# Output projection: channel groups re-dealt over the four PSUM banks, with new hand-offs between PE and DVE

A Trainium2 kernel in raw Bass, reviewed for correctness before it was run.

## The reference

~~~python
import math
import jax, jax.numpy as jnp
from jax import lax
import numpy as np
D_MODEL = 1024
BATCH = 1
SEQ = 256
DEPTH = 1
POOL_WIDTH = D_MODEL // 2
POOL_WINDOWS = (2, 4, 8, 16)
N_POOL_GROUPS = 4
POOL_GROUP = POOL_WIDTH // N_POOL_GROUPS
HEAD_DIM = 64
N_Q_HEADS = (D_MODEL // 2) // HEAD_DIM
N_KV_HEADS = N_Q_HEADS // 4
Q_PER_KV = N_Q_HEADS // N_KV_HEADS
ATTN_WIDTH = N_Q_HEADS * HEAD_DIM
KV_WIDTH = N_KV_HEADS * HEAD_DIM
WINDOW = 128
BLOCK = 128
N_BUCKETS = 32
MAX_DISTANCE = 128
N_EXPERTS = 32
TOP_K = 4
D_FF = D_MODEL
SWIGLU_LIMIT = 7.0
SWIGLU_ALPHA = 1.702
RMS_EPS = 1e-5
IN_WIDTH = POOL_WIDTH + ATTN_WIDTH + 2 * KV_WIDTH + 2 * D_MODEL
SPLITS = (POOL_WIDTH,
          POOL_WIDTH + ATTN_WIDTH,
          POOL_WIDTH + ATTN_WIDTH + KV_WIDTH,
          POOL_WIDTH + ATTN_WIDTH + 2 * KV_WIDTH,
          POOL_WIDTH + ATTN_WIDTH + 2 * KV_WIDTH + D_MODEL)
kernel_name = "hybrid_pool_swa_sink_moe"
def rmsnorm(x, g):
    xf = x.astype(jnp.float32)
    y = xf * lax.rsqrt(jnp.mean(xf * xf, axis=-1, keepdims=True) + RMS_EPS)
    return (y * g.astype(jnp.float32)).astype(x.dtype)
def t5_bucket(dist):
    max_exact = N_BUCKETS // 2
    d = np.maximum(dist, 1).astype(np.float32)
    large = max_exact + (np.log(d / max_exact) / math.log(MAX_DISTANCE / max_exact)
                         * (N_BUCKETS - max_exact)).astype(np.int32)
    large = np.minimum(large, N_BUCKETS - 1)
    return np.where(dist < max_exact, dist, large).astype(np.int32)
def multiscale_pool(u, pool_w, pool_scale):
    B, S, _ = u.shape
    ug = u.reshape(B, S, N_POOL_GROUPS, POOL_GROUP).astype(jnp.float32)
    cs = jnp.cumsum(ug, axis=1)
    cs0 = jnp.pad(cs, ((0, 0), (1, 0), (0, 0), (0, 0)))
    pos = jnp.arange(1, S + 1, dtype=jnp.float32)
    means = []
    for g, w in enumerate(POOL_WINDOWS):
        lo = jnp.pad(cs0[:, :S + 1 - w, g], ((0, 0), (w - 1, 0), (0, 0)))
        cnt = jnp.minimum(pos, float(w))[None, :, None]
        means.append((cs[:, :, g] - lo) / cnt)
    z = (jnp.stack(means, axis=2) - ug).astype(u.dtype)
    z = jnp.einsum('bsgc,gcd->bsgd', z, pool_w)
    return z.reshape(B, S, POOL_WIDTH) * pool_scale
def sliding_window_attention(q, k, v, sinks, rel_bias):
    B, S, _ = q.shape
    nb = S // BLOCK
    qb = q.reshape(B, nb, BLOCK, N_KV_HEADS, Q_PER_KV, HEAD_DIM)
    k4 = k.reshape(B, S, N_KV_HEADS, HEAD_DIM)
    v4 = v.reshape(B, S, N_KV_HEADS, HEAD_DIM)
    pad = ((0, 0), (BLOCK, 0), (0, 0), (0, 0))
    kp, vp = jnp.pad(k4, pad), jnp.pad(v4, pad)
    blk = (B, nb, BLOCK, N_KV_HEADS, HEAD_DIM)
    kb = jnp.concatenate([kp[:, :S].reshape(blk), k4.reshape(blk)], axis=2)
    vb = jnp.concatenate([vp[:, :S].reshape(blk), v4.reshape(blk)], axis=2)
    qi = np.arange(BLOCK)[:, None]
    kj = np.arange(2 * BLOCK)[None, :]
    dist = BLOCK + qi - kj
    in_band = (dist >= 0) & (dist < WINDOW)
    bucket = t5_bucket(np.clip(dist, 0, None))
    bias = jnp.transpose(rel_bias[bucket].astype(jnp.float32), (2, 0, 1))
    bias = bias.reshape(N_KV_HEADS, Q_PER_KV, BLOCK, 2 * BLOCK)
    kpos = (np.arange(nb)[:, None, None] - 1) * BLOCK + kj[None]
    mask = in_band[None] & (kpos >= 0)
    scores = jnp.einsum('bnqhgd,bnkhd->bnhgqk', qb, kb,
                        preferred_element_type=jnp.float32) * (HEAD_DIM ** -0.5)
    scores = jnp.where(mask[None, :, None, None], scores + bias[None, None], -1e30)
    sink = jnp.broadcast_to(sinks.astype(jnp.float32).reshape(1, 1, N_KV_HEADS, Q_PER_KV, 1, 1),
                            scores.shape[:-1] + (1,))
    probs = jax.nn.softmax(jnp.concatenate([scores, sink], axis=-1), axis=-1)[..., :-1]
    out = jnp.einsum('bnhgqk,bnkhd->bnqhgd', probs.astype(v.dtype), vb)
    return out.reshape(B, S, ATTN_WIDTH)
def clamped_swiglu(hu):
    glu, lin = hu[..., ::2], hu[..., 1::2]
    glu = jnp.minimum(glu, SWIGLU_LIMIT)
    lin = jnp.clip(lin, -SWIGLU_LIMIT, SWIGLU_LIMIT)
    return glu * jax.nn.sigmoid(SWIGLU_ALPHA * glu) * (lin + 1.0)
def moe(h, w_router, b_router, w_up, b_up, w_down, b_down):
    B, S, D = h.shape
    t = h.reshape(-1, D)
    logits = (t @ w_router + b_router).astype(jnp.float32)
    top_vals, top_idx = lax.top_k(logits, TOP_K)
    top_w = jax.nn.softmax(top_vals, axis=-1)
    gates = jnp.einsum('tk,tke->te', top_w, jax.nn.one_hot(top_idx, N_EXPERTS, dtype=jnp.float32))
    out = jnp.zeros((t.shape[0], D), jnp.float32)
    for e in range(N_EXPERTS):
        act = clamped_swiglu(t @ w_up[e] + b_up[e])
        out = out + gates[:, e:e + 1] * (act @ w_down[e] + b_down[e]).astype(jnp.float32)
    return out.astype(h.dtype).reshape(B, S, D)
def setup_inputs(seed: int = 0) -> dict:
    key = jax.random.key(seed)
    ks = jax.random.split(key, 20)
    f32 = jnp.float32
    n = lambda k, shape, s: jax.random.normal(k, shape, f32) * s
    return {
        "x": n(ks[0], (BATCH, SEQ, D_MODEL), 1.0),
        "norm1_g": 1.0 + n(ks[1], (DEPTH, D_MODEL), 0.02),
        "w_in": n(ks[2], (DEPTH, D_MODEL, IN_WIDTH), D_MODEL ** -0.5),
        "pool_w": n(ks[3], (DEPTH, N_POOL_GROUPS, POOL_GROUP, POOL_GROUP), POOL_GROUP ** -0.5),
        "pool_scale": 1.0 + n(ks[4], (DEPTH, POOL_WIDTH), 0.02),
        "w_pool_proj": n(ks[5], (DEPTH, POOL_WIDTH, D_MODEL), POOL_WIDTH ** -0.5),
        "sinks": n(ks[6], (DEPTH, N_Q_HEADS), 1.0),
        "w_attn_proj": n(ks[7], (DEPTH, ATTN_WIDTH, D_MODEL), ATTN_WIDTH ** -0.5),
        "w_out": n(ks[8], (DEPTH, D_MODEL, D_MODEL), D_MODEL ** -0.5),
        "norm2_g": 1.0 + n(ks[9], (DEPTH, D_MODEL), 0.02),
        "w_router": n(ks[10], (DEPTH, D_MODEL, N_EXPERTS), D_MODEL ** -0.5),
        "b_router": n(ks[11], (DEPTH, N_EXPERTS), 0.01),
        "w_up": n(ks[12], (DEPTH, N_EXPERTS, D_MODEL, 2 * D_FF), D_MODEL ** -0.5),
        "b_up": n(ks[13], (DEPTH, N_EXPERTS, 2 * D_FF), 0.01),
        "w_down": n(ks[14], (DEPTH, N_EXPERTS, D_FF, D_MODEL), D_FF ** -0.5),
        "b_down": n(ks[15], (DEPTH, N_EXPERTS, D_MODEL), 0.01),
        "rel_bias": n(ks[16], (N_BUCKETS, N_Q_HEADS), 0.5),
        "final_g": 1.0 + n(ks[17], (D_MODEL,), 0.02),
    }
def reference(x, norm1_g, w_in, pool_w, pool_scale, w_pool_proj, sinks, w_attn_proj, w_out,
              norm2_g, w_router, b_router, w_up, b_up, w_down, b_down, rel_bias, final_g):
    for l in range(DEPTH):
        h = rmsnorm(x, norm1_g[l])
        u, q, k, v, g_pool, g_attn = jnp.split(h @ w_in[l], SPLITS, axis=-1)
        y_pool = multiscale_pool(u, pool_w[l], pool_scale[l]) @ w_pool_proj[l]
        y_attn = sliding_window_attention(q, k, v, sinks[l], rel_bias) @ w_attn_proj[l]
        mixed = jax.nn.sigmoid(g_pool) * y_pool + jax.nn.sigmoid(g_attn) * y_attn
        x = x + mixed @ w_out[l]
        x = x + moe(rmsnorm(x, norm2_g[l]), w_router[l], b_router[l], w_up[l], b_up[l],
                    w_down[l], b_down[l])
    return rmsnorm(x, final_g)
_drawn_inputs = setup_inputs
def setup_inputs(seed=0):
    import zlib
    import numpy as np
    out = dict(_drawn_inputs(seed))
    spreads = {}
    factors = {'sinks': 2.829, 'b_up': 8.0, 'b_down': 8.0, 'final_g': 2.871}
    for name, (base, spread) in spreads.items():
        noise = np.random.default_rng([zlib.crc32(name.encode()), seed]).standard_normal(out[name].shape)
        drawn = base * np.exp(spread * noise) if base else spread * noise
        out[name] = __import__('jax').numpy.asarray(drawn.astype(out[name].dtype))
    for name, factor in factors.items():
        out[name] = (out[name] * factor).astype(out[name].dtype)
    return out
~~~

## The kernel before

This version failed with a data race:

~~~text
PsumBankConflict: PSUM bank conflict (core 0): DVE READ(bank3) and the earlier PE WRITE(bank3) both use PSUM bank 3, partitions 0-31, and nothing orders them: the earlier instruction is PE instruction #407 and engine DVE is only synchronized with PE instructions through #403. Two engines may not access one 2048-byte PSUM bank within the same 32-partition quadrant at the same time, reads included and whether or not their bytes overlap (here partitions 0-127 on PE and 0-127 on DVE): the bank is one single-ported RAM per partition and the hardware does not arbitrate. On trn2 the NEFF runs to completion and NRT reports TRAINIUM_NC_ERROR_TYPE_PSUM_COLLISION (NRT_EXEC_COMPLETED_WITH_ERR, code 1004), a colliding read can return corrupted data and a colliding Activation or DVE write is mostly dropped; measured for every pairing of a PE write, an Activation read or write and a DVE read or write in one block, clean across quadrants and across banks. Order the two with a semaphore wait, or put them on different banks. (neuron-cc's scheduler fences such pairs, in a pass concourse does not run; Tile serializes the accesses to each PSUM bank.)
Prior Instruction I-1628 :  PE Matmult out=[dt.float32@bank3_set+256:[[512, 128], [1, 256]]] in=[dt.float32@m_buf_set+1792:[[2048, 128], [1, 256]], dt.float32@ring_set+3073:[[40960, 128], [8, 128]]] start_tensor_calc=False stop_tensor_calc=True tile_size=(128, 128) tile_position=(0, 0)  update:S[unit_done]++1
[cut]
~~~

Parts that the change does not touch are left out, as marked.

~~~python
import math
from contextlib import ExitStack
import numpy as np
import concourse.bass as bass
from concourse import mybir
F32 = mybir.dt.float32
I32 = mybir.dt.int32
ALU = mybir.AluOpType
ACT = mybir.ActivationFunctionType
AX = mybir.AxisListType
P = 128
D = 1024
SEQ = 256
TT = SEQ // P
KD = D // P
POOL_WIDTH = 512
POOL_WINDOWS = (2, 4, 8, 16)
NG = len(POOL_WINDOWS)
PAD = max(POOL_WINDOWS)
HEADS, KV_HEADS, HD = 8, 2, 64
ATTN_WIDTH = HEADS * HD
KW = ATTN_WIDTH // P
WINDOW = 128
N_BUCKETS, MAX_DISTANCE = 32, 128
MASKED = -1e30
E, TOP_K = 32, 4
LIMIT, ALPHA, EPS = 7.0, 1.702, 1e-5
SLOTS = P // 2
PASSES = E // 2
ROUNDS = SEQ // SLOTS - 1
LISTED = 16
NJ, CH = 4, 512
CF = CH // 2
UNRANKED = 1024.0
R = 10
SLOT = KD * CH
LANDED = 16
C_U, C_KV, C_Q, C_GP, W_POOL, C_GPA, W_ATTN, C_GA, C_GA2, W_OUT0, W_OUT1 = range(11)
MIXER_LOADS = 11
W_IN_LOAD = [C_U, C_Q, C_KV, C_GP, C_GPA, C_GA, C_GA2]
GATE_POOL_AT = POOL_WIDTH + ATTN_WIDTH + 2 * KV_HEADS * HD
GATE_ATTN_AT = GATE_POOL_AT + D
KK, MH = 4, 2
UP_LOADS = 2 * KK
LOADS = UP_LOADS + 2 * MH
ALL_LOADS = MIXER_LOADS + PASSES * LOADS
UNITS = ([(f"xT{m}", "act") for m in range(4)]
# ... lines 48 to 58 left out
UNIT = {name: n for n, (name, _) in enumerate(UNITS)}
# ... lines 60 to 73 left out
def hybrid_block_kernel(nc, x, norm1_g, w_in, pool_w, pool_scale, w_pool_proj, sinks, w_attn_proj,
# ... lines 75 to 79 left out
    skew = nc.dram_tensor("skew", [HEADS, 3 * WINDOW], F32, kind="Internal").ap()
    with ExitStack() as ctx:
        def sb(name, shape, dt=F32):
            return ctx.enter_context(nc.sbuf_tensor(name, shape, dt))
        def sem(name):
            return ctx.enter_context(nc.semaphore(name))
        ring = sb("ring", [P, R, SLOT])
        bank = [ctx.enter_context(nc.psum_tensor(f"bank{i}", [P, CH], F32)) for i in range(8)]
# ... lines 88 to 114 left out
        bmap = swi[0:N_BUCKETS + 1, 0:3 * WINDOW]
        x1sq = [swi[:, i * SEQ:(i + 1) * SEQ].rearrange("p (t s) -> p t s", t=TT) for i in range(2)]
        route = swi[:, 0:6 * TT * E].rearrange("p (n t e) -> p n t e", n=6, t=TT)
        above, equal, count_eq, chosen, expd, dist_max = (route[:, n] for n in range(6))
# ... lines 119 to 156 left out
        scores1 = ring[:, 7, 0:2048].rearrange("p (h k) -> p h k", h=HEADS)
        scores0 = ring[:, 7, 2048:3072].rearrange("p (h k) -> p h k", h=HEADS)
        band = ring[:, 8, 0:2048].rearrange("p (h k) -> p h k", h=HEADS)
        xT = ring[:, 8, 2048:4096].rearrange("p (k t) -> p k t", k=KD)
        qT = ring[:, 7, 3072:4096].rearrange("p (k t) -> p k t", k=KW)
        kT = ring[:, 9, 3072:3584].rearrange("p (k t) -> p k t", k=KV_HEADS)
        vv = ring[:, 9, 3584:3840].rearrange("p (t d) -> p t d", t=TT)
        probsT1 = ring[:, 9, 0:2048].rearrange("p (h k q) -> p h k q", h=HEADS, k=2)
        probsT0 = ring[:, 9, 2048:3072].rearrange("p (h q) -> p h q", h=HEADS)
        sums = [ring[:, 9, n * 1088:(n + 1) * 1088].rearrange("p (g t) -> p g t", g=NG) for n in range(2)]
        result = x1r
        fin_slot = ALL_LOADS % R
        fin_g = ring[:, fin_slot, 0:D]
        full = [sem(f"slot{i}_full") for i in range(R)]
        x_loaded = [sem("x0_loaded"), sem("x1_loaded")]
        g1x_loaded, psc_loaded, bias_in_loaded = sem("g1x_loaded"), sem("psc_loaded"), sem("bias_in_loaded")
        pw_loaded, sinks_loaded, router_loaded = sem("pw_loaded"), sem("sinks_loaded"), sem("router_loaded")
        bup_loaded, bdn_loaded, fin_loaded = sem("bup_loaded"), sem("bdn_loaded"), sem("fin_loaded")
        g2x_loaded = sem("g2x_loaded")
        skew_written, band_loaded, stored = sem("skew_written"), sem("band_loaded"), sem("stored")
        consts = sem("consts")
        unit_done = sem("unit_done")
        emptied = {"dve": sem("emptied_by_dve"), "act": sem("emptied_by_act")}
        dve_step, act_step, pool_step = sem("dve_step"), sem("act_step"), sem("pool_step")
        std_ready, rstd_ready = sem("std_ready"), sem("rstd_ready")
        diag_ready, hT_ready, x1r_ready = sem("diag_ready"), sem("hT_ready"), sem("x1r_ready")
        x1_copied = sem("x1_copied")
        xT_moved, w_out0_done, even_done = sem("xT_moved"), sem("w_out0_done"), sem("even_done")
        w_rt_ready, x1T_ready, x1sq_ready, x1sq_done = sem("w_rt_ready"), sem("x1T_ready"), sem("x1sq_ready"), sem("x1sq_done")
        summed = sem("summed")
        z_ready, negmax_ready = sem("z_ready"), sem("negmax_ready")
        exp_ready, probs_ready = sem("exp_ready"), sem("probs_ready")
        sig_ready, mixed_ready = sem("sig_ready"), sem("mixed_ready")
        centred, expd_ready = sem("centred"), sem("expd_ready")
        chosen_ready, gates_ready = sem("chosen_ready"), sem("gates_ready")
        extra_ready = sem("extra_ready")
        up_done, cols_done = sem("up_done"), sem("cols_done")
        glu_ready, lin_ready = sem("glu_ready"), sem("lin_ready")
        sigmoid_ready, gated_ready = sem("sigmoid_ready"), sem("gated_ready")
        hid_ready = sem("hid_ready")
        hidT_done, hidT_copied = sem("hidT_done"), sem("hidT_copied")
        down_done = sem("down_done")
        down0_done = sem("down0_done")
        tail_landed = [sem("tail0_landed"), sem("tail1_landed"), sem("tail2_landed")]
        gate4_ready, gateT_done, gateT_copied = sem("gate4_ready"), sem("gateT_done"), sem("gateT_copied")
        bias_done, bias_added = sem("bias_done"), sem("bias_added")
        y0_copied, y1_copied = sem("y0_copied"), sem("y1_copied")
        ids_ready = sem("ids_ready")
        pick_ready, spread_ready, rows_ready = sem("pick_ready"), sem("spread_ready"), sem("rows_ready")
        gather_done, xg_copied = sem("gather_done"), sem("xg_copied")
        spreadT_done, spreadT_copied = sem("spreadT_done"), sem("spreadT_copied")
        scatter_done = sem("scatter_done")
        added = sem("added")
        result_ready = sem("result_ready")
        def emptied_at(name):
            if name == "rstd_rows":
                return hT_ready, KD
            if name.startswith("outT"):
                return x1T_ready, 2 * int(name[4:]) + 2
            if name in ("back2", "back3"):
                return x1_copied, int(name[4:]) - 1
            n = UNIT[name]
            by = UNITS[n][1]
            return emptied[by], sum(b == by for _, b in UNITS[:n + 1])
        def load_at(n):
            return full[n % R], LANDED * (n // R + 1)
        up_banks, down_banks, turn_bank, gather_bank = bank[0:4], bank[4:6], bank[6], bank[7]
        scatter_banks = [bank[6], bank[7], bank[4], bank[5]]
        def x1_columns(j):
            t, half = j % 2, j // 2
            return acc[:, t, :].rearrange("p (q k) -> p k q", k=KD)[:, 4 * half:4 * half + 4, :]
        def slot_of(load):
            return (MIXER_LOADS + load) % R
        block = ctx.enter_context(nc.Block())
        @block.sync
        def _(sp):
            def load_w_in(n, c):
                wide = min(CH, w_in_d.shape[1] - c * CH)
                sp.dma_start(ring[:, n % R, 0:KD * wide].rearrange("p (k n) -> p k n", k=KD),
                             w_in_d[:, c * CH:c * CH + wide].rearrange("(p k) n -> p k n", p=P)).then_inc(full[n % R], LANDED)
            def load_rows(n, src):
                sp.dma_start(ring[:, n % R, :].rearrange("p (k n) -> p k n", n=D),
                             src.rearrange("(k p) n -> p k n", p=P)).then_inc(full[n % R], LANDED)
            def load_expert(slot, load, pair, split=False):
                dst = ring[:, slot, :]
                if load < UP_LOADS:
# ... lines 243 to 263 left out
            load_rows(W_ATTN, w_attn_proj[0])
            sp.wait_ge(unit_done, UNIT["pool1"] + 1)
            for j in range(NJ):
                sp.dma_start(bup[j * E:(j + 1) * E, :], b_up[0][:, j * CH:(j + 1) * CH]).then_inc(bup_loaded, 16)
            sp.wait_ge(unit_done, UNIT["attn1"] + 1)
            load_w_in(C_GA, W_IN_LOAD.index(C_GA))
            load_w_in(C_GA2, W_IN_LOAD.index(C_GA2))
# ... lines 271 to 285 left out
            for g in range(PASSES):
                for load in range(LOADS):
                    if g == 0 and load < R:
                        sp.wait_ge(unit_done, UNIT[last_use[load]] + 1)
                        if load == 7:
                            sp.wait_ge(xT_moved, 2)
                        if load == 8:
                            sp.wait_ge(w_out0_done, 1)
                    else:
                        wait_freed(g, load)
# ... lines 296 to 318 left out
        def _(pool):
# ... lines 320 to 340 left out
            for step in range(NG):
# ... lines 342 to 346 left out
                nc.gpsimd.tensor_tensor(dst[:, step:NG, PAD:], src[:, step:NG, PAD:],
                                        src[:, step:NG, PAD - far:PAD + SEQ - far], ALU.add).then_inc(summed, 1)
                src = dst
        @block.scalar
        def _(act):
# ... lines 352 to 366 left out
            for m in range(4):
                act.wait_ge(unit_done, UNIT[f"xT{m}"] + 1)
                nc.scalar.copy(xT[:, 2 * m:2 * m + 2, :].rearrange("p k t -> p (k t)"), bank[UNIT[f"xT{m}"] % 8][:, :]).then_inc(emptied["act"], 1)
            act.dma_start(pwt, pool_w[0].rearrange("g c d -> c g d")).then_inc(pw_loaded, 16)
            act.dma_start(snk, sinks[0].partition_broadcast(P)).then_inc(sinks_loaded, 16)
# ... lines 372 to 375 left out
            for i in range(2):
                act.wait_ge(unit_done, UNIT[f"q{i}"] + 1)
                nc.scalar.mul(qT[:, 2 * i:2 * i + 2, :].rearrange("p k (b q) -> p (k b) q", q=P),
                              bank[UNIT[f"q{i}"] % 8][:, :].rearrange("p (b q) -> p b q", q=P)[:, :, ::-1],
                              HD ** -0.5).then_inc(emptied["act"], 1)
            act.wait_ge(psc_loaded, 16)
            for i in range(2):
                act.wait_ge(unit_done, UNIT[f"pool{i}"] + 1)
                for g in (2 * i, 2 * i + 1):
                    ins = nc.scalar.activation(pooledT[:, g, :], bank[UNIT[f"pool{i}"] % 8][:, (g % 2) * SEQ:(g % 2 + 1) * SEQ],
# ... lines 386 to 403 left out
            for i in range(1, 6, 2):
# ... lines 405 to 407 left out
                dst = dst.rearrange("p h k q -> p (h k q)") if i < 4 else dst.rearrange("p h q -> p (h q)")
                nc.scalar.copy(dst, bank[u % 8][:, :]).then_inc(emptied["act"], 1)
            for c in range(KD - 1, 2 * KD):
                gate_sigmoid(c)
            act.wait_ge(unit_done, UNIT[f"gate_attn{KD - 1}"] + 1)
            nc.scalar.copy(x1T[:, KD // 2:KD, :], xT[:, KD // 2:KD, :]).then_inc(xT_moved, 1)
            link(nc.scalar.activation(warm, eps, ACT.Sqrt))
            for c in range(KD):
                act.wait_ge(x1T_ready, c + 1)
                if c >= 2:
                    act.wait_ge(x1sq_done, c - 1)
                nc.scalar.activation(x1sq[c % 2], x1T[:, c, :].rearrange("p (t s) -> p t s", t=TT), ACT.Square).then_inc(x1sq_ready, 1)
            act.wait_ge(unit_done, UNIT["logits"] + 1)
            nc.scalar.activation(std[:, 0:TT], bank[UNIT["logits"] % 8][:, TT * E:TT * E + TT], ACT.Sqrt, bias=eps,
                                 scale=1.0 / D).then_inc(std_ready, TT)
            act.wait_ge(rstd_ready, 2 * TT)
            for j in range(4):
                t, half = j % 2, j // 2
                act.wait_ge(unit_done, UNIT[f"back{j}"] + 1)
                nc.scalar.activation(x1r[:, t, half * CH:(half + 1) * CH], bank[UNIT[f"back{j}"] % 8][:, :], ACT.Copy,
                                     scale=rstd[:, t:t + 1]).then_inc(x1r_ready, 1)
            for j in range(2):
                nc.scalar.copy(x1_columns(j), bank[UNIT[f"back{j}"] % 8][:, :].rearrange("p (k q) -> p k q", k=4)).then_inc(emptied["act"], 1)
            link(nc.scalar.activation(warm, eps, ACT.Exp))
            for j in range(NJ):
# ... lines 433 to 436 left out
            def copy_spreadT(g):
                act.wait_ge(spreadT_done, g + 1)
                nc.scalar.copy(spreadT, down_banks[0][:, 0:SEQ]).then_inc(spreadT_copied, 1)
            def copy_hidT(g, m):
                act.wait_ge(hidT_done, g * MH + (m + 1))
                nc.scalar.copy(hidT[:, 4 * m:4 * m + 4, :].rearrange("p k s -> p (k s)"), turn_bank[:, :]).then_inc(hidT_copied, 1)
            def act_pass(g, first):
                copy_spreadT(g)
                if first:
                    act.wait_ge(gateT_done, 1)
                    nc.scalar.copy(gateT, down_banks[1][:, 0:SEQ]).then_inc(gateT_copied, 1)
                for j in range(NJ):
                    act.wait_ge(glu_ready, g * NJ + (j + 1))
# ... lines 450 to 476 left out
        def _(pe):
# ... lines 478 to 498 left out
            b = begin("bias_rows")
            nc.tensor.matmul(b[0:HEADS, 0:3 * WINDOW], rel, bmap, start=True, stop=True).then_inc(unit_done, 1)
            def chunk(n, wide=CH):
                return ring[:, n % R, 0:KD * wide].rearrange("p (k n) -> p k n", k=KD)
# ... lines 503 to 517 left out
            b = begin("kv")
            project(b[:, 0:SEQ], chunk(C_KV), 0, hT, KD)
            for t in range(TT):
                for k in range(KD):
                    ins = nc.tensor.matmul(b[:, SEQ + t * P:SEQ + (t + 1) * P], hT[:, k, t * P:(t + 1) * P],
                                           chunk(C_KV)[:, k, P:2 * P], start=(k == 0), stop=(k == KD - 1))
            ins.then_inc(unit_done, 1)
            pe.wait_ge(*load_at(C_Q))
            for i in range(2):
                b = begin(f"q{i}")
                for c in (2 * i, 2 * i + 1):
                    ins = project(b[:, (c % 2) * SEQ:(c % 2 + 1) * SEQ], chunk(C_Q), c, hT, KD)
                ins.then_inc(unit_done, 1)
            pe.wait_ge(pw_loaded, 16)
            pe.wait_ge(z_ready, 1)
            for i in range(2):
                b = begin(f"pool{i}")
                for g in (2 * i, 2 * i + 1):
                    ins = nc.tensor.matmul(b[:, (g % 2) * SEQ:(g % 2 + 1) * SEQ], pwt[:, g, :], zT[:, g, :], start=True, stop=True)
                ins.then_inc(unit_done, 1)
            pe.wait_ge(*emptied_at("q1"))
            pe.wait_ge(*emptied_at("kv"))
            for blk, keys, groups in ((1, 2 * WINDOW, ((0, 1, 2, 3), (4, 5, 6, 7))), (0, WINDOW, (tuple(range(8)),))):
                for n, hs in enumerate(groups):
                    bs = [begin(f"scores{blk}_{2 * n + odd}") for odd in range(2)]
                    for at, h in enumerate(hs):
                        lo = HD * (h % 2)
                        ins = nc.tensor.matmul(bs[h % 2][:, (at // 2) * keys:(at // 2 + 1) * keys],
                                               qT[lo:lo + HD, h // 2, blk * P:(blk + 1) * P],
                                               kT[lo:lo + HD, h // 4, 0:keys], start=True, stop=True)
                        if at >= len(hs) - 2:
                            ins.then_inc(unit_done, 1)
            def gated(kind, at, w_load, rhs, channels, rhs_ready):
                for c in channels:
# ... lines 552 to 554 left out
                    b = begin(f"{kind}{c}")
                    project(b[:, 0:SEQ], chunk(n, wide), (at + c * P) % CH // P, hT, KD)
                    if c == 0:
                        pe.wait_ge(*load_at(w_load))
                        pe.wait_ge(*emptied_at(rhs_ready))
                    w = ring[:, w_load % R, :].rearrange("p (k n) -> p k n", n=D)
                    project(b[:, SEQ:2 * SEQ], w, c, rhs, KW).then_inc(unit_done, 1)
            gated("gate_pool", GATE_POOL_AT, W_POOL, pooledT, range(KD - 1), "pool1")
            for i in range(6):
# ... lines 564 to 566 left out
                for n in range(4):
                    if i < 4:
                        src = scores1[:, 2 * i + n // 2, (n % 2) * P:(n % 2 + 1) * P]
                    else:
                        src = scores0[:, 4 * (i - 4) + n, :]
                    ins = nc.tensor.transpose(b[:, n * P:(n + 1) * P], src, ident[:, :])
                ins.then_inc(unit_done, 1)
            gated("gate_pool", GATE_POOL_AT, W_POOL, pooledT, [KD - 1], "pool1")
            for i in range(2):
                b = begin(f"attn{i}")
                if i == 0:
                    pe.wait_ge(*emptied_at("probsT4"))
                    pe.wait_ge(*emptied_at("probsT5"))
                for hp in (2 * i, 2 * i + 1):
                    at = (hp % 2) * SEQ
                    for blk, kt in ((0, 0), (1, 0), (1, 1)):
                        for h in (2 * hp, 2 * hp + 1):
                            lo = HD * (h % 2)
                            rhs = probsT1[:, h, kt, :] if blk else probsT0[:, h, :]
                            ins = nc.tensor.matmul(b[lo:lo + HD, at + blk * P:at + (blk + 1) * P],
                                                   vv[:, kt, HD * (h // 4):HD * (h // 4 + 1)], rhs,
                                                   start=(kt == 0), stop=(blk == kt))
                ins.then_inc(unit_done, 1)
            gated("gate_attn", GATE_ATTN_AT, W_ATTN, attnT, range(KD), "attn1")
            outs = [begin(f"outT{i}") for i in range(4)]
            def out_part(c, k):
                w = ring[:, (W_OUT0 + k // 4) % R, :].rearrange("p (k n) -> p k n", n=D)
                return nc.tensor.matmul(outs[c // 2][:, (c % 2) * SEQ:(c % 2 + 1) * SEQ], w[:, k % 4, c:D:KD], mixedT[:, k, :],
                                        start=(k == 0), stop=(k == KD - 1), skip_group_check=True)
            pe.wait_ge(*load_at(W_OUT0))
            for k in range(4):
                pe.wait_ge(mixed_ready, k + 1)
                for c in range(KD):
                    ins = out_part(c, k)
            ins.then_inc(w_out0_done, 1)
            logit_bank = begin("logits")
            def logits_part(c):
                pe.wait_ge(x1T_ready, c + 1)
                for t in range(TT):
                    nc.tensor.matmul(logit_bank[:, t * E:(t + 1) * E], x1T[:, c, t * P:(t + 1) * P], w_rt[:, c, :],
                                     start=(c == 0), stop=(c == KD - 1), skip_group_check=True)
                pe.wait_ge(x1sq_ready, c + 1)
                for t in range(TT):
                    ins = nc.tensor.matmul(logit_bank[:, TT * E + t:TT * E + t + 1], x1sq[c % 2][:, t, :], ones[:, 0:1],
                                           start=(c == 0), stop=(c == KD - 1), skip_group_check=True)
                return ins
            def turn_back(j, ks):
                t, half = j % 2, j // 2
                for k in ks:
                    ins = nc.tensor.transpose(bank[UNIT[f"back{j}"] % 8][:, k * P:(k + 1) * P],
                                              x1T[:, 4 * half + k, t * P:(t + 1) * P], ident[:, :])
                return ins
            pe.wait_ge(*load_at(W_OUT1))
            pe.wait_ge(mixed_ready, KD)
            for c in range(KD):
                for k in range(4, KD):
                    ins = out_part(c, k)
                ins.then_inc((even_done, unit_done)[c % 2], 1)
                if c == 1:
                    pe.wait_ge(w_rt_ready, 1)
                if c >= 1:
                    logits_part(c - 1).then_inc(x1sq_done, 1)
            begin("back0")
            turn_back(0, range(3))
            logits_part(KD - 1).then_inc(unit_done, 1)
            turn_back(0, [3]).then_inc(unit_done, 1)
            for j in range(1, 4):
                begin(f"back{j}")
                turn_back(j, range(4)).then_inc(unit_done, 1)
            pe.wait_ge(consts, 10)
            pe.wait_ge(chosen_ready, 1)
            b = begin("ranks")
            nc.tensor.matmul(b[:, 0:E], before, chosen[:, 0, :], start=True, stop=True)
            nc.tensor.matmul(b[:, E:2 * E], ones, chosen[:, 0, :], start=True, stop=False)
            nc.tensor.matmul(b[:, E:2 * E], before, chosen[:, 1, :], start=False, stop=True).then_inc(unit_done, 1)
            b = begin("served")
            nc.tensor.matmul(b[:, 0:E], ones, chosen[:, 0, :], start=True, stop=False)
            nc.tensor.matmul(b[:, 0:E], ones, chosen[:, 1, :], start=False, stop=True).then_inc(unit_done, 1)
            def gather(g, half, b):
                pe.wait_ge(pick_ready, g + 1)
                for k in range(4):
                    for t in range(TT):
                        ins = nc.tensor.matmul(b[:, k * P:(k + 1) * P], x1r[:, t, (4 * half + k) * P:(4 * half + k + 1) * P],
                                               pick[:, t, :], start=(t == 0), stop=(t == TT - 1))
                ins.then_inc(gather_done, 1)
            def turn_spread(g):
                pe.wait_ge(spread_ready, g + 1)
                for t in range(TT):
                    ins = nc.tensor.transpose(down_banks[0][:, t * P:(t + 1) * P], spread[:, t, :], ident[:, :])
                ins.then_inc(spreadT_done, 1)
            def turn_gate():
                pe.wait_ge(gate4_ready, 1)
                for t in range(TT):
                    ins = nc.tensor.transpose(down_banks[1][:, t * P:(t + 1) * P], gate4[:, t].rearrange("p j e -> p (j e)"), ident[:, :])
                ins.then_inc(gateT_done, 1)
            def down_bias(t):
                for j in range(NJ):
                    ins = nc.tensor.matmul(bank[4 + j][:, 0:CF], gateT[j * E:(j + 1) * E, t * P:(t + 1) * P], bdn[j * E:(j + 1) * E, :],
                                           start=True, stop=True)
                ins.then_inc(bias_done, 1)
            def up_bias(g, start=True):
                pe.wait_ge(rows_ready, g + 1)
                for j in range(NJ):
                    nc.tensor.matmul(up_banks[j][:, :], row_buf[j * E:(j + 1) * E, 0:P], bup[j * E:(j + 1) * E, :], start=start,
                                     stop=False, skip_group_check=True)
            def turn_hid(g, m):
# ... lines 673 to 675 left out
                for c in range(4):
                    ins = nc.tensor.transpose(turn_bank[:, c * P:(c + 1) * P], hid[:, m * CH + c:(m + 1) * CH:4], ident[:, :])
                ins.then_inc(hidT_done, 1)
            def pe_pass(g, slot_load, following, split, first):
                def up(k, j, w):
                    for e in range(2):
                        ins = nc.tensor.matmul(up_banks[j][e * SLOTS:(e + 1) * SLOTS, :], xgT[:, k, e * SLOTS:(e + 1) * SLOTS],
                                               w[e].rearrange("p (k n) -> p k n", k=2)[:, k % 2, j * CH:(j + 1) * CH],
                                               start=(first and k == 0), stop=(k == KD - 1), skip_group_check=True)
                    return ins
                for kk in range(KK):
                    w = [slot_load(2 * kk + e) for e in range(2)]
# ... lines 688 to 794 left out
        def _(dve):
# ... lines 796 to 800 left out
            def unit(name):
                dve.wait_ge(unit_done, UNIT[name] + 1)
                return bank[UNIT[name] % 8]
            def empties(ins):
# ... lines 805 to 827 left out
            link(nc.vector.reciprocal(inv_cnt[:, :, :], inv_cnt[:, :, :]))
            link(nc.vector.tensor_scalar(ids0[:, :], ids0[:, :], -UNRANKED, None, ALU.add))
            link(nc.vector.tensor_copy(ids[:, :], ids0[:, :]))
            dve.wait_ge(consts, 7)
# ... lines 832 to 835 left out
            for kv in range(KV_HEADS):
                for half in range(2):
                    nc.vector.tensor_copy(kT[half * HD:(half + 1) * HD, kv, :], b[kv * HD:(kv + 1) * HD, 0:SEQ])
            empties(nc.vector.tensor_copy(vv.rearrange("p t d -> p (t d)"), b[:, SEQ:2 * SEQ]))
            dve.wait_ge(summed, NG)
            dve.wait_ge(*emptied_at("u1"))
# ... lines 842 to 847 left out
            for n in range(4):
                b = unit(f"scores1_{n}")
                h0 = 4 * (n // 2) + n % 2
                empties(nc.vector.tensor_tensor(scores1[:, h0:h0 + 3:2, :], b[:, :].rearrange("p (h k) -> p h k", h=2),
                                                band[:, h0:h0 + 3:2, :], ALU.add))
            for n in range(2):
                b = unit(f"scores0_{n}")
                empties(nc.vector.tensor_tensor(scores0[:, n:HEADS:2, :], b[:, :].rearrange("p (h k) -> p h k", h=4),
                                                band[:, n:HEADS:2, WINDOW:], ALU.add))
            dve.wait_ge(sinks_loaded, 16)
            dve.wait_ge(*emptied_at("scores0_1"))
# ... lines 859 to 864 left out
            dve.wait_ge(exp_ready, 1)
            link(nc.vector.tensor_tensor(stat[:, 3], stat[:, 3], stat[:, 2], ALU.add))
            link(nc.vector.reciprocal(stat[:, 4], stat[:, 3]))
            nc.vector.tensor_tensor(scores0, scores0, stat[:, 4, 0, :].unsqueeze(2).broadcast_to([P, HEADS, WINDOW]), ALU.mult)
            nc.vector.tensor_tensor(scores1, scores1, stat[:, 4, 1, :].unsqueeze(2).broadcast_to([P, HEADS, 2 * WINDOW]),
                                    ALU.mult).then_inc(probs_ready, 1)
            def gated(kind, c, n):
# ... lines 872 to 874 left out
                if kind == "gate_pool":
                    empties(nc.vector.tensor_tensor(mixedT[:, c, :], s, b[:, SEQ:2 * SEQ], ALU.mult))
                else:
                    if c >= 1:
                        dve.wait_ge(mixed_ready, c)
                    empties(nc.vector.tensor_tensor(swi[:, 2 * CF:3 * CF], s, b[:, SEQ:2 * SEQ], ALU.mult))
                    dve.wait_ge(*emptied_at(f"{kind}{c}"))
                    nc.vector.tensor_tensor(mixedT[:, c, :], mixedT[:, c, :], swi[:, 2 * CF:3 * CF], ALU.add).then_inc(mixed_ready, 1)
            for c in range(KD - 1):
                gated("gate_pool", c, c)
            for i in range(0, 6, 2):
                b = unit(f"probsT{i}")
                dst = probsT1[:, 2 * i:2 * i + 2] if i < 4 else probsT0[:, 4 * (i - 4):4 * (i - 4) + 4]
                dst = dst.rearrange("p h k q -> p (h k q)") if i < 4 else dst.rearrange("p h q -> p (h q)")
                empties(nc.vector.tensor_copy(dst, b[:, :]))
            gated("gate_pool", KD - 1, KD - 1)
            for i in range(2):
                b = unit(f"attn{i}")
                empties(nc.vector.tensor_copy(attnT[:, 2 * i:2 * i + 2, :].rearrange("p k (b q) -> p (k b) q", q=P),
                                              b[:, :].rearrange("p (b q) -> p b q", q=P)[:, :, ::-1]))
            for c in range(KD):
                gated("gate_attn", c, KD + c)
            dve.wait_ge(unit_done, UNIT[f"gate_attn{KD - 1}"] + 1)
            nc.vector.tensor_copy(x1T[:, 0:KD // 2, :], xT[:, 0:KD // 2, :]).then_inc(xT_moved, 1)
            dve.wait_ge(router_loaded, 32)
            dve.wait_ge(g2x_loaded, 16)
            nc.vector.tensor_tensor(w_rt, w_rt, g2x[:, :].unsqueeze(2).broadcast_to([P, KD, E]), ALU.mult).then_inc(w_rt_ready, 1)
            dve.wait_ge(xT_moved, 2)
            for c in range(KD):
                b = bank[UNIT[f"outT{c // 2}"] % 8]
                if c % 2 == 0:
                    dve.wait_ge(even_done, c // 2 + 1)
                else:
                    dve.wait_ge(unit_done, UNIT[f"outT{c // 2}"] + 1)
                nc.vector.tensor_tensor(x1T[:, c, :], x1T[:, c, :], b[:, (c % 2) * SEQ:(c % 2 + 1) * SEQ], ALU.add).then_inc(x1T_ready, 1)
            dve.wait_ge(consts, 9)
            b = unit("logits")
            dve.wait_ge(std_ready, 2 * TT)
            nc.vector.reciprocal(rstd[:, 0:TT], std[:, 0:TT]).then_inc(rstd_ready, TT)
            dve.wait_ge(rstd_ready, 2 * TT)
            nc.vector.scalar_tensor_tensor(logits[:, 0, :], b[:, 0:E], rstd[:, 0:1], b_rt[:, :], ALU.mult, ALU.add)
            ins = nc.vector.scalar_tensor_tensor(logits[:, 1, :], b[:, E:2 * E], rstd[:, 1:2], b_rt[:, :], ALU.mult, ALU.add)
            empties(ins)
            dve.wait_ge(*emptied_at("logits"))
            nc.vector.max(top[:, 0, :], logits[:, 0, :])
            link(nc.vector.max(top[:, 1, :], logits[:, 1, :]))
            fourth = top[:, :, TOP_K - 1:TOP_K]
            nc.vector.tensor_tensor(fourths, top[:, :, 0:TOP_K], fourth.broadcast_to([P, TT, TOP_K]), ALU.is_equal)
            nc.vector.tensor_tensor(above, logits, fourth.broadcast_to([P, TT, E]), ALU.is_gt)
            link(nc.vector.tensor_tensor(equal, logits, fourth.broadcast_to([P, TT, E]), ALU.is_equal))
            nc.vector.tensor_reduce(more, fourths, AX.X, ALU.add)
            for t in range(TT):
                ins = nc.vector.tensor_tensor_scan(count_eq[:, t, :], ones[:, 0:E], equal[:, t, :], 0.0, ALU.mult, ALU.add)
            link(ins)
            for t in range(TT):
                ins = nc.vector.scalar_tensor_tensor(equal[:, t, :], count_eq[:, t, :], more[:, t:t + 1], equal[:, t, :],
                                                     ALU.is_le, ALU.mult)
            link(ins)
            nc.vector.tensor_tensor(chosen, above, equal, ALU.add).then_inc(chosen_ready, 1)
            nc.vector.tensor_tensor(dist_max, logits, top[:, :, 0:1].broadcast_to([P, TT, E]), ALU.subtract).then_inc(centred, 1)
            dve.wait_ge(chosen_ready, 1)
            b = unit("ranks")
            empties(nc.vector.scalar_tensor_tensor(rank[:, :, :].rearrange("p t e -> p (t e)"), chosen.rearrange("p t e -> p (t e)"),
                                                   -UNRANKED, b[:, 0:2 * E], ALU.mult, ALU.add))
            dve.wait_ge(*emptied_at("ranks"))
            pick4 = pick.rearrange("p t (e s) -> p t e s", e=2)
# ... lines 941 to 953 left out
            def copy_xg(g, n, b):
                dve.wait_ge(gather_done, g * 2 + (n + 1))
                nc.vector.tensor_tensor(xgT[:, 4 * n:4 * n + 4, :], b[:, :].rearrange("p (k s) -> p k s", k=4),
                                        g2x[:, 4 * n:4 * n + 4].unsqueeze(2).broadcast_to([P, 4, P]), ALU.mult).then_inc(xg_copied, 1)
            def add(q):
                t, n = q % 2, q // 2
                nc.vector.tensor_tensor(acc[:, t, n * CH:(n + 1) * CH], acc[:, t, n * CH:(n + 1) * CH],
                                        scatter_banks[q][:, :], ALU.add).then_inc(added, 1)
            def add_bias(t):
                dve.wait_ge(bias_done, t + 1)
                for j in range(NJ):
                    ins = nc.vector.tensor_tensor(acc[:, t, j * CF:(j + 1) * CF], acc[:, t, j * CF:(j + 1) * CF],
                                                  bank[4 + j][:, 0:CF], ALU.add)
                ins.then_inc(bias_added, 1)
            def prepare(g):
# ... lines 969 to 973 left out
            def dve_pass(g, following):
                for j in range(NJ):
# ... lines 976 to 981 left out
                    dve.wait_ge(lin_ready, g * NJ + (j + 1))
                    nc.vector.scalar_tensor_tensor(lin, lin, 1.0, glu, ALU.add, ALU.mult).then_inc(gated_ready, 1)
                    dve.wait_ge(gated_ready, g * NJ + (j + 1))
                    dve.wait_ge(sigmoid_ready, g * NJ + (j + 1))
# ... lines 986 to 1043 left out
            with dve.If(extras > 0):
                with dve.Fori(0, extras) as t:
                    pair = dve.value_load(x_pair[0:1, bass.ds(t, 1)], min_val=0, max_val=PASSES - 1)
                    nc.vector.tensor_scalar(ids[:, :], ids0[:, :], x_off[:, bass.ds(t, 1)], None, ALU.add).then_inc(ids_ready, 1)
                    dve.wait_ge(ids_ready, t + 1)
                    build_pick(pair)
# ... lines 1050 to 1063 left out
_INS = ["x", "norm1_g", "w_in", "pool_w", "pool_scale", "w_pool_proj", "sinks", "w_attn_proj", "w_out", "norm2_g",
        "w_router", "b_router", "w_up", "b_up", "w_down", "b_down", "rel_bias", "final_g"]
def kernel(**inputs):
# ... lines 1067 to 1070 left out
    for name in _INS:
        a = np.ascontiguousarray(inputs[name])
        arrays[f"in_{name}"] = a
        args.append(nc.dram_tensor(f"in_{name}", a.shape, mybir.dt.from_np(a.dtype), kind="ExternalInput").ap())
    arrays["in_buckets"] = bucket_map()
    args.append(nc.dram_tensor("in_buckets", arrays["in_buckets"].shape, F32, kind="ExternalInput").ap())
    out = nc.dram_tensor("out", (1, SEQ, D), F32, kind="ExternalOutput").ap()
# ... lines 1078 to 1081 left out
~~~

## The change

The eight 256-column channel groups of the transposed output projection are dealt over four PSUM banks as `c % 4`, with `c // 4` choosing the half. DVE can then add group c into `x1T` while PE finishes group c+1 in a different bank. The first four groups signal `first_done` and the last four complete the `outT` units. Before PE returns to a bank it waits on `x1T_ready` for the earlier half to be consumed, which removes the bank conflict and keeps the router logits pipelined per channel group.

~~~diff
--- before.py
+++ after.py
@@ -180,9 +180,9 @@
         dve_step, act_step, pool_step = sem("dve_step"), sem("act_step"), sem("pool_step")
         std_ready, rstd_ready = sem("std_ready"), sem("rstd_ready")
         diag_ready, hT_ready, x1r_ready = sem("diag_ready"), sem("hT_ready"), sem("x1r_ready")
         x1_copied = sem("x1_copied")
-        xT_moved, w_out0_done, even_done = sem("xT_moved"), sem("w_out0_done"), sem("even_done")
+        xT_moved, w_out0_done, first_done = sem("xT_moved"), sem("w_out0_done"), sem("first_done")
         w_rt_ready, x1T_ready, x1sq_ready, x1sq_done = sem("w_rt_ready"), sem("x1T_ready"), sem("x1sq_ready"), sem("x1sq_done")
         summed = sem("summed")
         z_ready, negmax_ready = sem("z_ready"), sem("negmax_ready")
         exp_ready, probs_ready = sem("exp_ready"), sem("probs_ready")
@@ -211,9 +211,9 @@
         def emptied_at(name):
             if name == "rstd_rows":
                 return hT_ready, KD
             if name.startswith("outT"):
-                return x1T_ready, 2 * int(name[4:]) + 2
+                return x1T_ready, int(name[4:]) + 5
             if name in ("back2", "back3"):
                 return x1_copied, int(name[4:]) - 1
             n = UNIT[name]
             by = UNITS[n][1]
@@ -590,9 +590,9 @@
             gated("gate_attn", GATE_ATTN_AT, W_ATTN, attnT, range(KD), "attn1")
             outs = [begin(f"outT{i}") for i in range(4)]
             def out_part(c, k):
                 w = ring[:, (W_OUT0 + k // 4) % R, :].rearrange("p (k n) -> p k n", n=D)
-                return nc.tensor.matmul(outs[c // 2][:, (c % 2) * SEQ:(c % 2 + 1) * SEQ], w[:, k % 4, c:D:KD], mixedT[:, k, :],
+                return nc.tensor.matmul(outs[c % 4][:, (c // 4) * SEQ:(c // 4 + 1) * SEQ], w[:, k % 4, c:D:KD], mixedT[:, k, :],
                                         start=(k == 0), stop=(k == KD - 1), skip_group_check=True)
             pe.wait_ge(*load_at(W_OUT0))
             for k in range(4):
                 pe.wait_ge(mixed_ready, k + 1)
@@ -618,11 +618,13 @@
                 return ins
             pe.wait_ge(*load_at(W_OUT1))
             pe.wait_ge(mixed_ready, KD)
             for c in range(KD):
+                if c >= 4:
+                    pe.wait_ge(x1T_ready, c - 3)
                 for k in range(4, KD):
                     ins = out_part(c, k)
-                ins.then_inc((even_done, unit_done)[c % 2], 1)
+                ins.then_inc((first_done, unit_done)[c // 4], 1)
                 if c == 1:
                     pe.wait_ge(w_rt_ready, 1)
                 if c >= 1:
                     logits_part(c - 1).then_inc(x1sq_done, 1)
@@ -900,14 +902,14 @@
             dve.wait_ge(g2x_loaded, 16)
             nc.vector.tensor_tensor(w_rt, w_rt, g2x[:, :].unsqueeze(2).broadcast_to([P, KD, E]), ALU.mult).then_inc(w_rt_ready, 1)
             dve.wait_ge(xT_moved, 2)
             for c in range(KD):
-                b = bank[UNIT[f"outT{c // 2}"] % 8]
-                if c % 2 == 0:
-                    dve.wait_ge(even_done, c // 2 + 1)
+                b = bank[UNIT[f"outT{c % 4}"] % 8]
+                if c < 4:
+                    dve.wait_ge(first_done, c + 1)
                 else:
-                    dve.wait_ge(unit_done, UNIT[f"outT{c // 2}"] + 1)
-                nc.vector.tensor_tensor(x1T[:, c, :], x1T[:, c, :], b[:, (c % 2) * SEQ:(c % 2 + 1) * SEQ], ALU.add).then_inc(x1T_ready, 1)
+                    dve.wait_ge(unit_done, UNIT[f"outT{c - 4}"] + 1)
+                nc.vector.tensor_tensor(x1T[:, c, :], x1T[:, c, :], b[:, (c // 4) * SEQ:(c // 4 + 1) * SEQ], ALU.add).then_inc(x1T_ready, 1)
             dve.wait_ge(consts, 9)
             b = unit("logits")
             dve.wait_ge(std_ready, 2 * TT)
             nc.vector.reciprocal(rstd[:, 0:TT], std[:, 0:TT]).then_inc(rstd_ready, TT)
~~~

## The check

The check is the build for the chip, then a run in the instruction-level simulator with its race detector on. The run must end, and the outputs must be finite and agree with the reference within bounds. The ways it can end:

A. it passes
B. a data race: two accesses to the same memory (SBUF, PSUM or DRAM) that nothing orders, a PSUM bank conflict among them
C. a semaphore race: a wait that different increments can meet, or an increment or clear that is not ordered with a wait and can change what the wait sees
D. deadlock or hang: instructions wait on each other for ever, whether the build finds the cycle, the simulator stops, or the run times out
E. NaN or inf turns up in an output or on the way
F. wrong values: finite, but they differ from the reference by more than the check allows
G. a read of memory that was never written or still holds another tile's data, or an access out of bounds
H. the build refuses the kernel: no space, an operand or instruction that the hardware rules do not allow, or a check of the builder such as low-precision accumulation
I. the chip stops the program with an error

## The review, before the run

**Bank conflict on outT banks.** The failing run places `outT0` in bank 3, so `outs` are banks 3 to 6. DVE reads group c < 4 after `dve.wait_ge(first_done, c + 1)`. By then PE has issued all k < 4 parts and moves on to c+1 in another bank. PE returns to bank c % 4 at c = 4..7, after `pe.wait_ge(x1T_ready, c - 3)`, which means the add of group c-4 has completed. The second read waits for `UNIT[f"outT{c - 4}"] + 1`, and nothing writes that bank again before a later unit. The reported conflict is closed.

**Counts.** `first_done` gets 4 increments, against waits 1..4. `unit_done` gets 4 increments in order outT0..outT3, then logits, then back0, so unit numbering holds. `x1T_ready` reaches 8. The last read of `outT{i}` is group i+4, so `int(name[4:]) + 5` is right. Each of these three semaphores has a single incrementing engine, which leaves no semaphore race on them.

**Deadlock.** At c = 4 PE needs `x1T_ready` >= 1, but `logits_part(2)` at c = 3 has already waited for 3. DVE's adds need only `xT_moved` and PE signals issued earlier. ACT's `x1sq_done` wait of c-1 is met by `logits_part(c - 2)`. No cycle was found.

**Ring slots.** `w_out0_done` still follows the last k < 4 matmul. W_OUT1 is last read at c = 7, before outT3's `unit_done`. Safe.

**Layout.** The PE half `(c // 4) * SEQ` and bank `c % 4` match DVE's read, and `w[:, k % 4, c:D:KD]` is unchanged. Safe.

**Accumulation bits, the least trusted place.** `out_part` uses `start=(k == 0)` for every c, while the first phase runs k outside c. Two groups are therefore open at once in each bank. In the Trainium skill's PSUM page, a starting matmul clears the written bits of the whole 2 KiB bank on the quadrants it writes, and a later matmul without start overwrites wherever the bit is clear.

Trace bank 3:
- (k=0, c=0) starts, sets the bits of columns 0:256 and writes part 0.
- (k=0, c=4) starts, clears the whole bank's bits and sets only columns 256:512.
- (k=1, c=0) has start false and finds columns 0:256 clear, so it overwrites part 0.
- k = 2..7 then accumulate on part 1.

Groups 0..3 thus lose the k = 0 term, one eighth of the contraction. Groups 4..7 are complete. All 128 partitions are written, so no quadrant separates the two groups. The old pairing had the same defect on even c, but its run stopped at the race before values could be compared.

`logits_part` repeats the pattern in one bank. At c = 0 four groups start in turn (two logits blocks, two square-sum columns), and each start clears the bits of those before it. At c = 1 both logits blocks and the first square sum are overwritten. Only the last column keeps its c = 0 term. Logits miss 128 of 1024 channels for every token, and `rstd` for tokens 0..127 comes from about seven eighths of the sum. Top-4 routing then changes for many tokens.

`skip_group_check=True` on both silences a check. It does not alter `start`, and no zero fill with start-free matmuls is visible. The repair is to start only the first group issued in each bank: c < 4 for outT, t = 0 of the logits.

The other groups shown do not interleave this way. `kv`, `gather` and `ranks` are sequential, while `attn` and `up` split by partitions 0-63 and 64-127.

**NaN.** Overwriting stores valid finite products and every column read was written. The square sum stays positive. Not expected.

**Remaining doubt.** ACT and DVE both read the `back2` and `back3` banks. The DVE side is in omitted lines, so its ordering against `x1r_ready` could not be confirmed. A pass would need a simulator that clears bits only over the written columns.

Chances: A 27, B 7, C 1, D 3, E 1, F 58, G 1, H 1, I 1.

Forecast: F

## The result

The version gave wrong values.

~~~text
output 0 (1, 256, 1024): relative error 2.767e-01 (under 2e-2 is asked for); farthest at (0, 176, 762): 2.242443084716797 for -2.6641793251037598
~~~

## The repair

A later version passed the same check. Against the failing version:

~~~diff
--- before.py
+++ after.py
@@ -586,35 +586,35 @@
                             ins = nc.tensor.matmul(b[lo:lo + HD, at + blk * P:at + (blk + 1) * P],
                                                    vv[:, kt, HD * (h // 4):HD * (h // 4 + 1)], rhs,
                                                    start=(kt == 0), stop=(blk == kt))
                 ins.then_inc(unit_done, 1)
             gated("gate_attn", GATE_ATTN_AT, W_ATTN, attnT, range(KD), "attn1")
             outs = [begin(f"outT{i}") for i in range(4)]
             def out_part(c, k):
                 w = ring[:, (W_OUT0 + k // 4) % R, :].rearrange("p (k n) -> p k n", n=D)
                 return nc.tensor.matmul(outs[c % 4][:, (c // 4) * SEQ:(c // 4 + 1) * SEQ], w[:, k % 4, c:D:KD], mixedT[:, k, :],
-                                        start=(k == 0), stop=(k == KD - 1), skip_group_check=True)
+                                        start=(k == 0 and c < 4), stop=(k == KD - 1), skip_group_check=True)
             pe.wait_ge(*load_at(W_OUT0))
             for k in range(4):
                 pe.wait_ge(mixed_ready, k + 1)
                 for c in range(KD):
                     ins = out_part(c, k)
             ins.then_inc(w_out0_done, 1)
             logit_bank = begin("logits")
             def logits_part(c):
                 pe.wait_ge(x1T_ready, c + 1)
                 for t in range(TT):
                     nc.tensor.matmul(logit_bank[:, t * E:(t + 1) * E], x1T[:, c, t * P:(t + 1) * P], w_rt[:, c, :],
-                                     start=(c == 0), stop=(c == KD - 1), skip_group_check=True)
+                                     start=(c == 0 and t == 0), stop=(c == KD - 1), skip_group_check=True)
                 pe.wait_ge(x1sq_ready, c + 1)
                 for t in range(TT):
                     ins = nc.tensor.matmul(logit_bank[:, TT * E + t:TT * E + t + 1], x1sq[c % 2][:, t, :], ones[:, 0:1],
-                                           start=(c == 0), stop=(c == KD - 1), skip_group_check=True)
+                                           start=False, stop=(c == KD - 1), skip_group_check=True)
                 return ins
             def turn_back(j, ks):
                 t, half = j % 2, j // 2
                 for k in ks:
                     ins = nc.tensor.transpose(bank[UNIT[f"back{j}"] % 8][:, k * P:(k + 1) * P],
                                               x1T[:, 4 * half + k, t * P:(t + 1) * P], ident[:, :])
                 return ins
             pe.wait_ge(*load_at(W_OUT1))
             pe.wait_ge(mixed_ready, KD)
~~~

## Which parts matter

Each of these was run through the same check:

- only the part of the repair at lines 595 to 595 (from `start=(k == 0), stop=(k == KD - 1), skip_group_check=True)`) of the failing version: gave wrong values ("output 0 (1, 256, 1024): relative error 2.452e-01 (under 2e-2 is asked for); farthest at (0, 93, 478): -0.033211007714271545 for -4.487311363220215")
- only the part of the repair at lines 607 to 607 (from `start=(c == 0), stop=(c == KD - 1), skip_group_check=True)`) of the failing version: gave wrong values, as before
- only the part of the repair at lines 611 to 611 (from `start=(c == 0), stop=(c == KD - 1), skip_group_check=True)`) of the failing version: gave wrong values ("output 0 (1, 256, 1024): relative error 2.280e-01 (under 2e-2 is asked for); farthest at (0, 54, 346): -2.6392993927001953 for -6.99330997467041")
- the repair without its part at lines 595 to 595 (from `start=(k == 0), stop=(k == KD - 1), skip_group_check=True)`) of the failing version: gave wrong values ("output 0 (1, 256, 1024): relative error 1.743e-01 (under 2e-2 is asked for); farthest at (0, 176, 348): 5.129139423370361 for 1.155138611793518")
- the repair without its part at lines 607 to 607 (from `start=(c == 0), stop=(c == KD - 1), skip_group_check=True)`) of the failing version: gave wrong values ("output 0 (1, 256, 1024): relative error 1.677e-01 (under 2e-2 is asked for); farthest at (0, 101, 967): -2.7332825660705566 for 1.5005958080291748")
- the repair without its part at lines 611 to 611 (from `start=(c == 0), stop=(c == KD - 1), skip_group_check=True)`) of the failing version: gave wrong values ("output 0 (1, 256, 1024): relative error 2.452e-01 (under 2e-2 is asked for); farthest at (0, 93, 478): -0.033211007714271545 for -4.487311363220215")

## Why

The fault is in three accumulation flags that the change left as they were. `out_part` has `start=(k == 0)`, and both loops of `logits_part` have `start=(c == 0)`. In each place several accumulation groups are open at once in one PSUM bank, and more than one of them starts. A starting matmul clears the written bits of the whole bank on the quadrants it writes. A later matmul without start overwrites where the bit is clear.

In the projection, the first phase runs k outside c. At k = 0, for c below 4, group c writes the first half of `outs[c % 4]`, and group c + 4 then starts in the other half and clears the first half's bits. At k = 1, group c finds its bits clear and replaces its k = 0 term. Groups 0 to 3 lose one of eight terms; groups 4 to 7 keep all.

In the logits bank, four groups start in turn at c = 0: two logits blocks and two square-sum columns. Only the last keeps its bits. At c = 1 both logits blocks and the first square sum are overwritten, so they lack the c = 0 term. Everything written is finite, so the only symptom is the relative error of 2.767e-01.

The repair lets one group per bank start first:
- `start=(k == 0 and c < 4)`: groups 4 to 7 find clear bits, overwrite at k = 0, then add.
- `start=(c == 0 and t == 0)`: one start opens the logits bank.
- `start=False` on the square sums: they find clear bits at c = 0 and overwrite once.

This cures the arithmetic. `skip_group_check=True` is unchanged on all three lines.

The runs of parts fit the model closely. Line 607 alone changed nothing, because the square-sum starts of line 611 still clear both logits blocks afterwards. For the same reason the repair without line 611 gives exactly the message of line 595 alone, 2.452e-01 at (0, 93, 478). Without line 607 only the first logits block should lose its term, and the error is 1.677e-01. Without line 595 it is 1.743e-01. All three lines are needed.

The lines of the change itself (`first_done`, the `x1T_ready` wait, the `c % 4` dealing, `emptied_at`) stand untouched in the version that passed, so they are not the fault. The old pairing had the same overlap of starts on even c by reading; its run ended at the bank conflict, so its values were never compared.

The evidence does not settle how much of each error comes from changed routing and how much from the missing terms directly. No intermediate values are shown.

## On a chip

Yes, it would do harm: the Trainium skill's PSUM page reports as measured on trn2 that a second starting matmul in the same bank and quadrant makes the first group's next matmul overwrite its partial sum, with no error raised. The chip would return finite wrong numbers; no run on a chip is shown.

## The review in hindsight

The review was right in cause and in letter. The deciding step was tracing bank 3 in issue order: "(k=0, c=4) starts, clears the whole bank's bits and sets only columns 256:512", followed by group 0 overwriting at k = 1. It then carried the same trace into `logits_part` and found which groups lose their first term, and the runs of parts agree with that list.

It also refused to take `skip_group_check=True` as a sign of safety: "It does not alter `start`".

The repair it gave was right but brief: "start only the first group issued in each bank: c < 4 for outT, t = 0 of the logits". That covers the square sums only by implication. Its own trace shows that their starts come last and clear both logits blocks, so naming them would have been clearer. The run of line 607 alone shows that the logits line has no effect while they remain.

The 27 left for a pass was generous after a trace with no open step; the stated reason was a simulator that might clear only written columns, whereas the PSUM page gives the whole bank as the region cleared.

## What to carry to other kernels

When a loop order leaves several accumulation groups open in one PSUM bank, list the matmuls of that bank and quadrant in issue order and allow only the first to start while any of the groups is open; the others must have columns of their own and, unless the region was zero filled first and no matmul starts, find clear bits at their first matmul. Disjoint columns are needed but do not protect a group from another's start, because a start clears the bits of the whole bank on the quadrants it writes. Include small side columns, such as a sum of squares beside the logits: a late start there undoes a correct flag on every group still accumulating in that bank and quadrant. When a change cures a race, check the values too, since the earlier run may have stopped before any output was compared.
